# Two adaptive-norm gated attention layers with residuals on one core

A Trainium2 kernel in Tile, and a series of changes to it. Each change is traced through the code, then its result is given.

The kernel runs two attention layers over 256 tokens of width 1024, first with compressed blocks and shifted key blocks, then with a second projection set, and adds each gated result to `X`. Most engine calls go through `Proxy` into `Plan.record`, which notes the bytes each call reads and writes and makes later calls depend on earlier ones that overlap, unless both only read. `plan.issue` then simulates clocks for five engines, picks one ready op at a time, gives its tiles slots out of `tag.free`, and emits the real instructions in that order. Each slot is one pool tile, and the framework adds the semaphores that its access history of that tile calls for. Weights stream in by DMA, and the projection weights are split into high and low parts on the Scalar and Vector engines. Matmuls sum in PSUM tiles such as `ps` and `acc`, which the Scalar and Vector engines then read out.

## The inputs

The reference program's inputs, by name, type and shape:

~~~text
x: float32 [1, 256, 1024]
c: float32 [1, 1024]
positions: int32 [1, 256]
norm_g: float32 [2, 1024]
ada_w: float32 [2, 1024, 3072]
ada_b: float32 [2, 3072]
nsa_w_in: float32 [1, 1024, 3632]
nsa_w_out: float32 [1, 1024, 1024]
nsa_q_norm: float32 [1, 64]
nsa_k_norm: float32 [1, 3, 64]
nsa_cmp_pe: float32 [1, 2, 32, 64]
nsa_cmp_w1: float32 [1, 2, 2048, 256]
nsa_cmp_b1: float32 [1, 2, 256]
nsa_cmp_w2: float32 [1, 2, 256, 64]
nsa_gate_b: float32 [1, 48]
moba_w_in: float32 [1, 1024, 2560]
moba_w_out: float32 [1, 1024, 1024]
moba_q_norm: float32 [1, 64]
moba_k_norm: float32 [1, 64]
~~~

## The kernel

This version passes the check below. Parts that the changes do not touch are left out, as marked.

~~~python
from contextlib import ExitStack, contextmanager, nullcontext
import concourse.bass as bass
import concourse.tile as tile
from concourse import mybir
from concourse._compat import with_exitstack
from concourse.masks import make_identity
from concourse.tensor_handle import PSumTensorHandle, SBTensorHandle
F32 = mybir.dt.float32
F32R = mybir.dt.float32r
BF16 = mybir.dt.bfloat16
I32 = mybir.dt.int32
AF = mybir.ActivationFunctionType
OP = mybir.AluOpType
AX = mybir.AxisListType
P = 128
S = 256
D = 1024
HEADS = 16
KVH = 4
HD = 64
EPS = 1e-6
MASKED = -2e38
INV_FREQ = [float(500000.0 ** (-j / 8.0)) for j in range(8)]
TWO_PI = (6.28125, 0.0019350051879882812, 3.019916050062982e-07)
ROUND = 12582912.0
SIN = [1.0, -1 / 6, 1 / 120, -1 / 5040, 1 / 362880, -1 / 39916800, 1 / 6227020800]
COS = [1.0, -1 / 2, 1 / 24, -1 / 720, 1 / 40320, -1 / 3628800, 1 / 479001600, -1 / 87178291200]
ROW_C, ROW_G, ROW_ADA, ROW_B1, ROW_PE, ROWS = 0, 8, 24, 72, 76, 108
TICK = 10240 / 3
DEEP = 2e4
TILED, LATER, PAUSE, SWITCH = -0.5, 0, 93.0, 440.0
SHORT_ROWS, SMALL, BEHIND, EARLY_RATE = 1.1, 7e4, 5500.0, 348.0
ISSUE, FIRST_BYTE, RATE, LANDED = 450.0, 1500.0, 315.0, 700.0
LATER_BY = []
SHIFT = {i: d for a, b, d in LATER_BY for i in range(a, b + 1)}
HOLD = {}
class Tag:
    def __init__(self, name, pool, n, bufs, dtype, space):
        self.name, self.pool, self.n, self.bufs, self.dtype, self.space = name, pool, n, bufs, dtype, space
        self.tiles, self.slots = [], {}
        self.free = [(0.0, k) for k in range(bufs)]
        self.next = 0
class Plan:
    SEEN = {"T": 197.0, "A": 162.0, "V": 148.0, "G": 200.0, "S": 200.0}
    AHEAD = 250.0
    START = {"T": 1500.0, "A": 790.0, "V": 1500.0, "G": 5800.0, "S": 190.0}
    def __init__(self, nc):
        self.nc = nc
        self.engines = {"T": nc.tensor, "A": nc.scalar, "V": nc.vector, "G": nc.gpsimd, "S": nc.sync}
        self.ops, self.tags, self.tiles, self.history, self.masks = [], {}, {}, {}, {}
        self.level, self.open, self.count = 0, None, 0
        for e in self.engines:
            setattr(self, e, Proxy(self, e))
    def tag(self, name, pool, n, bufs, dtype=F32, space=bass.MemoryType.SB):
        self.tags[name] = Tag(name, pool, n, bufs, dtype, space)
    def tile(self, tag, *dims):
# ... lines 57 to 63 left out
        assert size <= t.n, (tag, dims)
        self.tiles[name] = {"tag": t, "place": len(t.tiles), "left": 0, "slot": None, "end": 0.0}
        t.tiles.append(name)
        ap = handle.ap()[:, :size]
        if len(dims) > 1:
            letters = "abcdef"[:len(dims)]
            ap = ap.rearrange(f"p ({' '.join(letters)}) -> p {' '.join(letters)}", **dict(zip(letters, dims)))
        return ap
    @contextmanager
    def at(self, level):
        before, self.level = self.level, level
        yield
        self.level = before
    @contextmanager
    def group(self, *needs, after=()):
        self.open = self._new(None)
        self.open["needs"] |= {a.tensor.name for a in needs}
        self.open["deps"].update(after)
        yield self.open
        self.open = None
    def _new(self, engine):
        op = {"id": len(self.ops), "engine": engine, "calls": [], "deps": set(), "needs": set(), "cost": 0.0,
              "level": self.level, "end": None, "columns": 0.0}
        self.ops.append(op)
        return op
# ... lines 89 to 103 left out
    def _touch(self, op, ap, write):
# ... lines 105 to 112 left out
        keep = []
        for entry in seen:
            other, w, q0, q1, k = entry
            hit = other != op["id"] and (write or w) and q0 < p1 and p0 < q1 and k & m
            if hit:
                op["deps"].add(other)
            if not (write and other != op["id"] and p0 <= q0 and q1 <= p1 and not k & ~m):
                keep.append(entry)
        keep.append((op["id"], write, p0, p1, m))
        self.history[name] = keep
    def record(self, engine, method, args, kw):
        op = self.open or self._new(engine)
        op["engine"] = op["engine"] or engine
        assert op["engine"] == engine
        aps = [a for a in list(args) + list(kw.values()) if isinstance(a, bass.AP)]
        outs = [aps[0]] + ([kw["accum_out"]] if "accum_out" in kw else [])
        for a in aps:
            if not any(a is o for o in outs):
                self._touch(op, a, False)
        for a in outs:
            self._touch(op, a, True)
        op["calls"].append((method, args, kw))
        op["cost"] += self._cost(engine, method, args, kw, aps)
        if "dma" in method:
            op["bytes"] = self.bytes
        if engine == "T":
            op["mode"] = (aps[1].shape[0], aps[1].shape[-1]) if "tile_position" in kw else None
        return op
    def _cost(self, engine, method, args, kw, aps):
        def free(a):
            n = 1
            for _, k in a.ap[1:]:
                n *= k
            return n
        if "dma" in method:
            self.bytes = free(aps[0]) * aps[0].shape[0] * 4
            if aps[1].shape[-1] <= 128 and self.bytes > 1e5:
                self.bytes *= SHORT_ROWS
            if self.bytes <= 1e5:
                self.bytes += SMALL
            return max(ISSUE, self.bytes / RATE) if engine == "S" else ISSUE
        psum = any(str(a.space).endswith(bass.MemoryType.PSUM) for a in aps)
        n = max(free(a) for a in aps)
        if engine == "T":
            if method == "transpose":
                return 262.0 if aps[1].dtype == F32 else 180.0
            cols = free(aps[2])
            if aps[2].dtype == F32:
                m, rows = free(aps[1]), aps[1].shape[0]
                if "tile_position" in kw and m * rows <= 64 * P:
                    if rows < P:
                        return max(cols * 2.02 * max(32, m) / P, 269.0)
                    return max(cols * 4.03 * max(32, m) / P, 60.0)
                return 2 * max(cols * 2.14, 264.0)
            return max(cols * (1.07 if aps[2].dtype == F32R else 1.0), 264.0)
        if engine == "A":
            return 0.833 * n + (51.0 if psum else 94.0) + 93.0 * sum(isinstance(kw.get(k), bass.AP) for k in ("bias", "scale", "accum_out"))
        if engine == "G":
            return 1.5 * n + 270.0
        if method == "reciprocal":
            return 6.5 * n + 68.0
        fast = not psum and (method == "tensor_copy" or method.startswith("tensor_scalar"))
        pointers = len(aps) - 2 if method.startswith("tensor_scalar") else 0
        return (0.521 if fast else 1.042) * n + 68.0 + 61.0 * pointers
    @staticmethod
    def _safe(tag, k):
        if k not in tag.known:
            held = tag.early | {k}
            end = max(tag.last[h] for h in held)
            tag.known[k] = all(
                sum(a not in held and a not in tag.done for a in tag.alive[b]) + len(held) <= tag.bufs
                for b in range(tag.next, len(tag.tiles)) if b not in held and b not in tag.given and tag.first[b] <= end)
        return tag.known[k]
    @staticmethod
    def _rank(op, e, mode):
        if e == "T" and op["level"] >= 0 and op["mode"] and mode:
            return TILED
        if e == "T" and op["mode"] and op["level"] > 0:
            return op["level"] + LATER
        return op["level"]
    def issue(self, opening=()):
# ... lines 194 to 196 left out
        for op in ops:
            op["wait"] = len(op["deps"])
            for d in op["deps"]:
                after[d].append(op["id"])
# ... lines 201 to 235 left out
        for op in ops:
            op["at"], op["key"] = HOLD.get(op["id"], 0.0), op["id"] + SHIFT.get(op["id"], 0)
            if not op["wait"]:
                ready[op["engine"]].append(op)
        done = 0
        while done < len(ops):
            best = None
            for e, ops_e in ready.items():
# ... lines 244 to 247 left out
                for op in ops_e:
# ... lines 249 to 269 left out
                    found.append((t, self._rank(op, e, mode), op["key"], op))
                    first = t if first is None else min(first, t)
                pick = min(found, key=lambda f: f[:3]) if found else None
                if pick:
                    soon = [f for f in found if f[1] < 0 and f[1] < pick[1] and f[0] <= pick[0] + self.AHEAD
                            and f[0] < pick[0] + pick[3]["cost"]]
                    if soon:
                        pick = min(soon, key=lambda f: (f[1], f[0], f[2]))
                if pick and (best is None or pick[0] < best[0]):
                    best = pick + (e,)
            start, _, _, op, e = best
            ready[e].remove(op)
            for n in op["needs"]:
                t = self.tiles[n]
                if t["slot"] is None:
                    tag = t["tag"]
                    gate = closed.get(tag.name)
                    if gate and not gate["called"]:
                        gate["called"] = True
                        gate["call"]()
                    slot = min(tag.free)
                    tag.free.remove(slot)
                    t["slot"] = slot[1]
                    tag.given.add(t["place"])
                    tag.early.add(t["place"])
                    while tag.next in tag.given:
                        tag.early.discard(tag.next)
                        tag.next += 1
                    tag.known.clear()
            cost = op["cost"]
            if e == "T":
                tick = int(start // TICK)
                if op["mode"] != mode:
                    cost += SWITCH
                mode = op["mode"]
                cost = cost * (1 / 2.4 if tally.get(tick - 1, 0.0) >= 3060.0 else 1 / 1.2)
                tally[tick] = tally.get(tick, 0.0) + op["cost"]
                if (start + cost) // TICK > tick:
                    cost += PAUSE
            end = start + cost
            clock[e] = end
            seen = end + self.SEEN[e]
            if "bytes" in op:
                if e != "S":
                    seen = start + (BEHIND if op["level"] > 0 else 2400.0)
                else:
                    wire = max(wire, start + ISSUE + FIRST_BYTE) + op["bytes"] / (EARLY_RATE if start < 5e4 else RATE)
                    seen = wire + (450.0 if start < 5e4 else LANDED)
                    landings.append(seen)
                    if start < DEEP:
                        clock[e] = max(start + ISSUE, landings[-8] if len(landings) >= 8 else 0.0)
            op["end"], op["begin"] = seen, start
            for n in op["needs"]:
                t = self.tiles[n]
                t["left"] -= 1
                t["end"] = max(t["end"], seen)
                if not t["left"]:
                    t["tag"].free.append((t["end"], t["slot"]))
                    t["tag"].early.discard(t["place"])
                    t["tag"].done.add(t["place"])
                    t["tag"].known.clear()
                    for g in gates:
                        if t["tag"].name in g["for"]:
                            g["left"] -= 1
                            g["end"] = max(g["end"], t["end"])
            for a in after[op["id"]]:
                b = ops[a]
                b["at"] = max(b["at"], end if e == b["engine"] == "T" else seen)
                b["wait"] -= 1
                if not b["wait"]:
                    ready[b["engine"]].append(b)
            for method, args, kw in op["calls"]:
                r = getattr(self.engines[e], method)(*[self._real(a) for a in args],
                                                     **{k: self._real(a) for k, a in kw.items()})
            done += 1
        return max(clock.values())
    def _real(self, a):
        if not isinstance(a, bass.AP) or a.tensor.name not in self.tiles:
            return a
        t = self.tiles[a.tensor.name]
        tag, k = t["tag"], t["slot"]
        if k not in tag.slots:
            pool = tag.pool() if callable(tag.pool) else tag.pool
            tag.slots[k] = pool.tile([P, tag.n], tag.dtype, name=f"{tag.name}_{k}", tag=f"{tag.name}_{k}", bufs=1)
        real = bass.AP(tag.slots[k].tensor, a.offset, a.ap)
        return real if a.dtype == tag.dtype else real.bitcast(a.dtype)
class Proxy:
    def __init__(self, plan, engine):
        self.plan, self.engine = plan, engine
    def __getattr__(self, method):
        return lambda *args, **kw: self.plan.record(self.engine, method, args, kw)
# ... lines 361 to 384 left out
):
    nc = tc.nc
    ctx.enter_context(tc.manual_schedule())
    const = ctx.enter_context(tc.tile_pool(name="const", bufs=1))
    work = ctx.enter_context(tc.tile_pool(name="work", bufs=1))
    psum = ctx.enter_context(tc.tile_pool(name="psum", bufs=1, space=bass.MemoryType.PSUM))
    plan = Plan(nc)
    T, A, V, G, Q = plan.T, plan.A, plan.V, plan.G, plan.S
    tile_of = plan.tile
    FIRST_OF_ALL, URGENT, CHAIN, FILL = -2, -1, 0, 1
    early = {"ctx": tc.tile_pool(name="early", bufs=1)}
    early["pool"] = early["ctx"].__enter__()
    late = {}
    def open_late():
        early["ctx"].__exit__(None, None, None)
        late["pool"] = ctx.enter_context(tc.tile_pool(name="attn", bufs=1))
    KP = 2
    W1_HOME = ("p", "zT")
    SPINS = 8
    START = [("s", 2, 2), ("k", 1), ("s", 4, 2), ("k", 2), ("s", 6, 2), ("k", 3)]
# ... lines 405 to 421 left out
    ATTN = {"qg": (1024, 5, F32R), "zT": (512, 4, F32), "p": (512, 6, F32),
# ... lines 423 to 425 left out
    def rows_of(ap, n):
        return bass.AP(tensor=ap.tensor, offset=ap.offset, ap=[[P, n], [1, P]])
    def row_to_all(ap, off, n):
        return bass.AP(tensor=ap.tensor, offset=ap.offset + off, ap=[[0, P], [1, n]])
    R = tile_of("y", P)[:ROWS - 8]
    RC = tile_of("rot", P)[0:8]
    ROWV = tile_of("y", 432)[0:1]
    PR = tile_of("rs2", 2, P)[0:2]
    X = const.tile([P, 2, D], F32, name="X")
    NB = tile_of("gate", 6, HD)
    GBIAS = const.tile([P, 48], F32, name="GBIAS")
    def row(ap, n):
        return bass.AP(tensor=ap.tensor, offset=ap.offset, ap=[[n, 1], [1, n]])
    with plan.at(FIRST_OF_ALL):
# ... lines 440 to 452 left out
    identF = const.tile([P, P], F32, name="identF")
    make_identity(nc, identF)
    condz = const.tile([P, 8, 32], F32, name="condz")
    nc.gpsimd.memset(condz, 0.0)
    invf = const.tile([P, 8], F32, name="invf")
    for j in range(8):
        nc.gpsimd.memset(invf[:, j:j + 1], INV_FREQ[j])
    selP = const.tile([P, 2], F32, name="selP")
# ... lines 461 to 463 left out
    selC = const.tile([P, 2, KVH, 16], F32, name="selC")
# ... lines 465 to 468 left out
    def keep(sl, pattern, base):
        nc.gpsimd.affine_select(sl, sl, pattern=pattern, base=base, channel_multiplier=1,
                                compare_op=OP.is_ge, fill=MASKED)
    causal = const.tile([P, 3 * P], BF16, name="causal")
    nc.gpsimd.memset(causal, 0.0)
    keep(causal[:, P:2 * P], [[-1, P]], 0)
    maskC = const.tile([P, 2, 16], F32, name="maskC")
# ... lines 476 to 478 left out
    ones = const.tile([P, P], F32, name="ones")
    nc.gpsimd.memset(ones, 1.0)
    identR = const.tile([P, P], F32R, name="identR")
    V.tensor_copy(identR, identF)
    emask = const.tile([P, 2], F32, name="emask")
    V.tensor_reduce(emask, identF.rearrange("p (j e n) -> p e j n", e=2, n=16), axis=AX.XY, op=OP.add)
    RT = const.tile([P, ROWS], F32, name="RT")
    def columns(rows, at):
        n = rows.shape[0]
        t = tile_of("ps", 512)
        T.transpose(t[:, :n], rows, identF[:n, :n])
        V.tensor_copy(RT[:, at:at + n], t[:, :n])
    sg = const.tile([P, 8], F32, name="sg")
# ... lines 492 to 518 left out
        def by(ap):
            return ap.rearrange("p (m h) d -> p m h d", m=nm)
        def tab(ap):
            return ap[:, :, None, :].to_broadcast([q, nm, nh, ap.shape[2]])
# ... lines 523 to 540 left out
    def load(src, tag="raw"):
        t = tile_of(tag, *src.shape[1:])
        with plan.at(CHAIN):
            Q.dma_start(t, src)
        return t
    def piece(w, kp, *cols, tag="raw"):
        t, at = tile_of(tag, KP, sum(n for _, n in cols)), 0
        with plan.at(CHAIN):
            for c0, n in cols:
                Q.dma_start(t[:, :, at:at + n],
                            w[kp * KP * P:(kp + 1) * KP * P, c0:c0 + n].rearrange("(k p) n -> p k n", p=P))
                at += n
        return t
    def parts_of(t, into=None):
        n = t.shape[2]
        hi, lo = into or (tile_of("hi", KP, n), tile_of("lo", KP, n))
        with plan.at(FILL):
            A.copy(hi, t)
            V.tensor_sub(lo, t, hi.bitcast(F32))
        return hi, lo
    def ada_piece(l, kk, c0, n, tag="raw"):
        step = 1024 // n
        return load(bass.AP(tensor=ada_w.tensor, offset=ada_w.offset + (l * D + kk * P) * 3 * D + c0,
                            ap=[[3 * D, P], [P * 3 * D, step], [1, n]]), tag)
# ... lines 565 to 587 left out
    AB = {l: const.tile([P, 2, 8], F32, name=f"AB{l}") for l in range(2)}
    def ada_ss(l, k0, nk, loaded=None):
# ... lines 590 to 610 left out
        V.tensor_add(a_, tv[:, :, 1], RT[:, b + 8:b + 8 + nk])
        V.scalar_tensor_tensor(a_, a_, 1.0, RT[:, ROW_G + 8 * l + k0:ROW_G + 8 * l + k0 + nk], op0=OP.add, op1=OP.mult)
        V.tensor_add(b_, tv[:, :, 0], RT[:, b:b + nk])
    def ada_all():
        acc = tile_of("ps", 512)
        for kk in range(8):
            w = [ada_piece(1, kk, c0, D)[:, 0] for c0 in (0, D)]
            with plan.at(FILL), plan.group():
                for s in range(2):
                    for h in range(2):
                        j = 2 * s + h
                        T.matmul(acc[32 * j:32 * j + 32], condz[:, kk], w[s][:, 512 * h:512 * h + 512],
                                 start=(kk == 0), stop=(kk == 7), tile_position=(0, 32 * j))
            if kk < 7:
                yield
        g = tile_of("row", 512)
        A.copy(g, acc)
        t = tile_of("ps", 512)
# ... lines 629 to 632 left out
        a_, b_ = (AB[1][:, s].rearrange("p (h q) -> p h q", h=2) for s in range(2))
        def rt(at):
            return RT[:, at:at + 8].rearrange("p (h q) -> p h q", h=2)
        V.tensor_add(a_, tv[:, 1], rt(ROW_ADA + 32))
        V.scalar_tensor_tensor(a_, a_, 1.0, rt(ROW_G + 8), op0=OP.add, op1=OP.mult)
        V.tensor_add(b_, tv[:, 0], rt(ROW_ADA + 24))
    gates_of = {}
    def ada_gate(l):
        gate = gates_of[l] = tile_of("gate", D)
        bias = bass.AP(tensor=ada_b.tensor, offset=ada_b.offset + l * 3 * D + 2 * D, ap=[[D, 1], [1, D]])
        G.memset(gate, 0.0)
        Q.dma_start(gate[0:1], bias)
        for kk in range(8):
            w = ada_piece(l, kk, 2 * D, D)[:, 0, :]
            with plan.at(FILL):
                A.activation(w, w, AF.Copy, scale=condz[:, kk, 0:1])
                G.dma_start(gate, w, accum_op=OP.add)
            yield
        for s in range(2):
            t = tile_of("ps", 512)
            with plan.at(FILL):
                T.matmul(t, ones, gate[:, s * 512:(s + 1) * 512], start=True, stop=True)
                A.copy(gate[:, s * 512:(s + 1) * 512], t)
    side = []
    def beside(n=1):
        for _ in range(n):
            while side and next(side[0], side) is side:
                side.pop(0)
    def at_once(steps):
        for _ in steps:
            pass
    HT = const.tile([P, 2, 8, S], F32R, name="HT")
    def h_parts(hv, k0, nk, t0, nt):
        sl = (slice(k0, k0 + nk), slice(t0, t0 + nt))
        hi, lo = HT[:, 0, sl[0], sl[1]], HT[:, 1, sl[0], sl[1]]
        A.copy(hi, hv)
        V.tensor_sub(lo, hv, hi.bitcast(F32))
    def affine(dst, src, l, kt, eng):
        a_, b_ = AB[l][:, 0, kt:kt + 1], AB[l][:, 1, kt:kt + 1]
        if eng is A:
            A.activation(dst, src, AF.Identity, bias=b_, scale=a_)
        else:
            V.tensor_scalar(dst, src, a_, b_, op0=OP.mult, op1=OP.add)
    def x_scaled(m):
        xs = tile_of("n_in", D)
        ss = tile_of("ss", 16)[:, 0:1]
        A.activation(xs, X[:, m, :], AF.Square, accum_out=ss)
        V.tensor_scalar_mul(xs, X[:, m, :], rstd_of(ss, 1, 1.0 / D))
        return xs
    def product(acc, kp, m, w, lhs, first=True):
        hi, lo = w
        n = hi.shape[2]
        for k in range(KP):
            kt = KP * kp + k
            with plan.at(FILL):
                for i, (a, b) in enumerate(((0, hi), (0, lo), (1, hi))):
                    T.matmul(acc[:, :n], lhs(a, kt, m), b[:, k, :],
                             start=(first and kt == 0 and i == 0), stop=(kt == 7 and i == 2), skip_group_check=True)
    def of_h(a, kt, m):
        return HT[:, a, kt, m * P:(m + 1) * P]
    def of_g(a, kt, m):
        return GT[kt][:, a, m * P:(m + 1) * P]
    M0_ALL = [(0, 0), (1, 0), (2, 0), (3, 0), (0, 1), (1, 1), (2, 1), (3, 1)]
    EVEN = [(0, 0), (0, 1), (1, 0), (1, 1), (2, 0), (2, 1), (3, 0), (3, 1)]
    M0_FIRST = [(0, 0), (1, 0), (2, 0), (0, 1), (1, 1), (2, 1), (3, 0), (3, 1)]
    M0_LAST = [(0, 0), (0, 1), (1, 0), (2, 0), (3, 0), (1, 1), (2, 1), (3, 1)]
    def chunk(w, cols, done, lhs=of_h, order=EVEN, spread=0, have=()):
        accs = [tile_of("acc", 512) for _ in range(2)]
        seen, count = dict(have), [0, 0]
        for kp, m in order:
            if kp not in seen:
                seen[kp] = parts_of(piece(w, kp, *cols))
                beside(spread)
            product(accs[m], kp, m, seen[kp], lhs)
            count[m] += 1
            if count[m] == 8 // KP:
                done(m, accs[m])
# ... lines 710 to 729 left out
    def raw_part(dst, n):
        def done(m, acc):
            A.copy(dst[:, m, :], acc[:, 0:n])
        return done
# ... lines 734 to 767 left out
    def qt_tiles():
        return [tile_of("qg", 4, S) for g in range(KVH)]
    def scores(q, kt, g, k0, n, need):
        s = tile_of("ps", 2, 256)
        with plan.group(need):
            for e in range(2):
                T.matmul(s[:, e, 0:n], q[e], kt[:, 0, g, k0:k0 + n], start=(e == 0), stop=False)
                T.matmul(s[:, e, 0:n], q[e], kt[:, 1, g, k0:k0 + n], start=False, stop=(e == 1))
        return s
    def top(dst, src):
        V.tensor_reduce(dst, src, axis=AX.X, op=OP.max, negate=True)
    def masked_top(dst, src, neg, at):
        mask = causal[:, P - at:P - at + src.shape[-1]]
        V.tensor_tensor_reduce(dst, src, mask, -1.0, 3.0e38, op0=OP.add, op1=OP.min, accum_out=neg)
    def exps(dst, bias, total):
        A.activation(dst, dst, AF.Exp, bias=bias, scale=-1.0, accum_out=total)
    def inverse(sm):
        V.tensor_scalar_max(sm, sm, 1e-30)
        V.reciprocal(sm, sm)
    def p_transposed(block):
        pT = []
        for e in range(2):
            t = tile_of("ps", 512)
            with plan.group():
                for j in range(3):
                    T.transpose(t[:, j * P:(j + 1) * P], block(e, j), identF)
            s = tile_of("pT", 384)
            A.copy(s, t[:, 0:384])
            pT.append(s)
        return pT
    def values(o, parts, first):
        with nullcontext() if plan.open else plan.group():
            for n, (v, pT) in enumerate(parts):
                for e in range(2):
                    T.matmul(o[64 * e:64 * e + 64, 0:S], v[0], pT[e][:, 0:S], start=(first and n == 0), stop=False,
                             tile_position=(0, 64 * e))
                for e in range(2):
                    T.matmul(o[64 * e:64 * e + 64, P:S], v[1], pT[e][:, S:S + P], start=False,
                             stop=(n == len(parts) - 1), tile_position=(0, 64 * e))
    GT = {}
    def gated(i, o, zT):
        t = tile_of("g", S)
        V.scalar_tensor_tensor(t, zT, 0.5, o[:, :S], op0=OP.mult, op1=OP.mult)
        if i % 2 == 0:
            pair = tile_of("qg", 2, 2, S)
            GT[i], GT[i + 1] = pair[:, 0], pair[:, 1]
        A.copy(GT[i][:, 0, :], t)
        V.tensor_sub(GT[i][:, 1, :], t, GT[i][:, 0, :].bitcast(F32))
    def x_update(l, m, sl, acc):
        t = tile_of("y", sl.stop - sl.start)
        V.tensor_mul(t, acc, gates_of[l][:, sl])
        V.tensor_add(X[:, m, sl], X[:, m, sl], t)
    loaded, kv_w = {}, {}
    TABLES = 0
    R_AFTER = 0
    def load_stage(what, k0, nk=range(4)):
        if what == "s":
            n = nk * P
            loaded[k0] = [[ada_piece(0, kk, c0, n, "early") for c0 in (k0 * P, D + k0 * P)]
                          for kk in range(0, 8, 1024 // n)]
        else:
            for ci in nk:
                kv_w.setdefault(k0, []).append(piece(w_in, k0, FIRST[ci], tag="early"))
    FIRST = ((1024, 512), (1536, 512), (2048, 512), (0, 256))
    def load_columns(k):
        pieces = []
        for q in range(2):
            t = tile_of("early", 2, 4, P)
            pieces.append([t[:, 0], t[:, 1]])
            for s in range(2):
                with plan.at(CHAIN):
                    Q.dma_start(t[:, s], bass.AP(tensor=ada_w.tensor, offset=ada_w.offset + 4 * q * P * 3 * D + s * D + k * P,
                                                 ap=[[3 * D, P], [P * 3 * D, 4], [1, P]]))
        return pieces
    def load_rows(k):
        a, b = tile_of("early", 1024), tile_of("early", 768)
        rows = slice(k * P, (k + 1) * P)
        with plan.at(CHAIN):
            for c0 in (0, 512):
                Q.dma_start(a[:, c0:c0 + 512], w_in[rows, 1024 + c0:1536 + c0])
            Q.dma_start(b[:, 0:512], w_in[rows, 2048:2560])
            Q.dma_start(b[:, 512:768], w_in[rows, 0:256])
        return a, b
# ... lines 851 to 855 left out
    RT1 = const.tile([P, ROW_ADA + 16], F32, name="RT1")
# ... lines 857 to 882 left out
    KTA = const.tile([P, 2, KVH, 528], F32R, name="KTA")
    VA = const.tile([P, 2, 2, 256], F32, name="VA")
    def tables():
# ... lines 886 to 892 left out
        posf = const.tile([P, 2], F32, name="posf")
        V.tensor_copy(posf, t[:, 0:2])
        rot = const.tile([P, 7, 2, 8], F32, name="rot")
# ... lines 896 to 911 left out
        TCS = const.tile([P, 2, 32], F32, name="TCS")
# ... lines 913 to 923 left out
        NBc = const.tile([64, HD], F32, name="NBc")
        G.tensor_copy(NBc, NB[0:64, 1, :])
        TC = const.tile([P, 3, 2, HD], F32, name="TC")
        TR = const.tile([P, 6, 2, 16], F32, name="TR")
        TS = const.tile([P, 6, 2, 16], F32, name="TS")
# ... lines 929 to 936 left out
    def parts_2d(t, cuts, after=()):
        n = t.shape[1]
        hi, lo = tile_of("hi", n), tile_of("lo", n)
        for c0, c1 in zip(cuts, cuts[1:] + (n,)):
            with plan.at(FILL):
                A.copy(hi[:, c0:c1], t[:, c0:c1])
                with plan.group(after=after):
                    V.tensor_sub(lo[:, c0:c1], t[:, c0:c1], hi[:, c0:c1].bitcast(F32))
        return hi, lo
# ... lines 946 to 994 left out
    KC = [[tile_of("zT", KVH, 2 * HD) for m in range(2)] for kv in range(2)]
    for ci in (1, 2, 0):
        for m in range(2):
            acc = kv_acc[ci][m]
            if ci == 0:
                for kv in range(2):
                    src = acc[:, 256 * kv:256 * kv + 256].rearrange("p (g d) -> p g d", d=HD)
                    A.copy(KC[kv][m].rearrange("p g (a d) -> p g a d", a=2),
                           src[:, :, None, :].to_broadcast([P, KVH, 2, HD]))
            else:
# ... lines 1005 to 1007 left out
    def FLAT_A(m, e, kh):
        return e == 0
    FLAT = [[tile_of("p", 8, KVH, 16) for kh in range(2)] for kv in range(2)]
    for kv in range(2):
        for kh in range(2):
            at = ROW_PE + 16 * kv + 8 * kh
            V.tensor_copy(FLAT[kv][kh][:, :, :, 15], RT[:, at:at + 8][:, :, None].to_broadcast([P, 8, KVH]))
    for kv in range(2):
        for m in range(2):
            t = tile_of("ps", 512)
            with plan.group():
                for g in range(KVH):
                    T.transpose(t[:, g * P:(g + 1) * P], KC[kv][m][:, g, :], identF)
            tv = t.rearrange("p (g u r e) -> p e r g u", g=KVH, r=8, e=2)
            for e in range(2):
                ps = slice(64 * e, 64 * e + 64)
                for kh in range(2):
                    u0, n0 = (0, 8 * m) if kh == 0 else ((1, 0) if m == 0 else (0, 7))
                    nu = 15 - n0 if n0 else 8 - u0
                    to, of = FLAT[kv][kh][ps, :, :, n0:n0 + nu], tv[ps, e, :, :, u0:u0 + nu]
                    A.copy(to, of) if FLAT_A(m, e, kh) else V.tensor_copy(to, of)
    def cmp_steps(hid):
        for kq in range(4):
            w1 = [[load(bass.AP(tensor=nsa_cmp_w1.tensor, offset=nsa_cmp_w1.offset + (kv * 2048 + kq * 512 + k * P) * 256,
                                ap=[[256, P], [P * 256, 2], [1, 256]]), W1_HOME[k // 2]) for kv in range(2)] for k in (0, 2)]
            with plan.at(FILL), plan.group():
                for k in range(4):
                    for kv in range(2):
                        T.matmul(hid[64 * kv:64 * kv + 64, 0:256],
                                 FLAT[kv][kq // 2][:, 4 * (kq % 2) + k].rearrange("p g n -> p (g n)"), w1[k // 2][kv][:, k % 2, :],
                                 start=(kq == 0 and k == 0), stop=(kq == 3 and k == 3), tile_position=(0, 64 * kv))
            if kq < 3:
                yield
    hid = tile_of("ps", 512)
    side += [cmp_steps(hid), ada_all(), ada_gate(0)]
    QT = qt_tiles()
    gates = const.tile([P, 2, HEADS, 3], F32, name="gates")
    def q_and_gates(m, acc):
        A.copy(raw_q[:, m, 256:512], acc[:, 0:256])
        gl = tile_of("tiny", HEADS, 3)
        glf = gl.rearrange("p h i -> p (h i)")
        V.tensor_add(glf, acc[:, 256:304], GBIAS)
        A.activation(glf, glf, AF.Tanh, scale=0.5)
        V.tensor_scalar(gates[:, m, :, 0:2], gl[:, :, 0:3:2], 0.5, 0.5, op0=OP.mult, op1=OP.add)
        V.tensor_scalar(gates[:, m, :, 2], gl[:, :, 1], 0.5, 0.5, op0=OP.mult, op1=OP.add)
    chunk(w_in, ((256, 256), (2560, 48)), q_and_gates, spread=1)
    make_q(raw_q, 0, QT, 0)
    hidS = tile_of("g", 256)
    A.copy(hidS, hid[:, 0:256])
    hidT = tile_of("ps", 2, 2, 64)
    with plan.group():
        for cc in range(2):
            T.transpose(hidT[:, cc].rearrange("p v n -> p (v n)"), hidS[:, cc * P:(cc + 1) * P], identF)
    u = tile_of("pcT", 2, 2, 64)
    w2 = tile_of("pc", 2, 2, HD)
    Q.dma_start(w2, nsa_cmp_w2[0].rearrange("v (c p) d -> p v c d", p=P))
# ... lines 1064 to 1069 left out
    V.tensor_mul(s1, uf, uf)
    V.tensor_scalar(s1, s1, 0.044715, 1.0, op0=OP.mult, op1=OP.add)
    V.tensor_mul(s1, s1, uf)
    A.activation(s1, s1, AF.Tanh, scale=0.7978845608028654)
    V.tensor_scalar(s1, s1, 0.5, 0.5, op0=OP.mult, op1=OP.add)
    V.tensor_mul(uf, uf, s1)
# ... lines 1076 to 1082 left out
    kcm = const.tile([64, 96], F32, name="kcm")
    V.tensor_copy(kcm, cmp_ps[0:64, 0:96])
    TCc = const.tile([64, HD], F32, name="TCc")
    TSc = const.tile([64, 16], F32, name="TSc")
# ... lines 1087 to 1090 left out
    kcy = const.tile([64, 1, HD], F32, name="kcy")
# ... lines 1092 to 1103 left out
    Vbd = const.tile([P, 2, P], F32, name="Vbd")
# ... lines 1105 to 1121 left out
    pcT, ov = {}, {}
    def compressed(hf):
        s = tile_of("ps", 2, 8, 2, 16)
        pc = tile_of("pc", 2, 8, 16)
# ... lines 1126 to 1148 left out
    def pair_a(i):
# ... lines 1150 to 1168 left out
        for m in range(2):
            V.scalar_tensor_tensor(sm[:, m], sm[:, m], 1e30, gates[:, m, 2 * i:2 * i + 2, 1:3], op0=OP.min, op1=OP.mult)
        V.tensor_mul(ps[0], ps[0], sm[:, 0, :, :, None].to_broadcast([P, 2, 2, P]))
        for r in (1, 0):
            p = ps[2 - r]
            for e in range(2):
                V.tensor_scalar_mul(p[:, e, 0], p[:, e, 0], sm[:, 1, e, r:r + 1])
        p0, p1 = ps[0], (ps[2], ps[1])
        pT = []
        for r in (1, 0):
            def block(e, b):
                if b == 0:
                    return p0[:, e, r]
                k = (b - 1) if r == 1 else (2 - b)
                return p1[r][:, e, 0, k * P:(k + 1) * P]
            pT.insert(0, p_transposed(block))
        if j_ % 2 == 0:
            with plan.group():
                for j in range(j_, j_ + 2):
                    ov[hf, j] = tile_of("ps", 512)
                    T.matmul(ov[hf, j][:, 0:S], Vbd[32 * j:32 * j + 32, hf], pcT[hf][32 * j:32 * j + 32],
                             start=True, stop=False, tile_position=(32 * j, 0))
        o = ov[hf, j_]
        vs = slice(g * HD, (g + 1) * HD)
        values(o, [([VA[:, m, 1 - r, vs] for m in range(2)], pT[r]) for r in (1, 0)], False)
        gated(i, o, zT[i])
    for i in range(8):
        if i % 4 == 0:
            compressed(i // 4)
        pair_a(i)
        next(z_later, None)
        beside(3 if i < 6 else 1)
    squares = [tile_of("ss", 16) for m in range(2)]
    def x_part(l, m, sl, acc):
        x_update(l, m, sl, acc)
        k = sl.start // 256
        A.activation(tile_of("y", sl.stop - sl.start), X[:, m, sl], AF.Square, accum_out=squares[m][:, k:k + 1])
    def next_h(m):
        ss, xs = squares[m], tile_of("n_in", D)
        V.tensor_add(ss[:, 4:5], ss[:, 0:1], ss[:, 2:3])
        if m in FINE:
            V.tensor_add(ss[:, 4:5], ss[:, 4:5], ss[:, 3:4])
        r = rstd_of(ss[:, 4:5], 1, 1.0 / D)
        hv = tile_of("n_out", 8, P)
        for q in range(4):
            sl = slice(256 * q, 256 * q + 256)
            if q:
                A.activation(xs[:, sl], X[:, m, sl], AF.Copy, scale=r)
            else:
                V.tensor_scalar_mul(xs[:, sl], X[:, m, sl], r)
            t = tile_of("ps", 2, P)
            with plan.group():
                for k in range(2):
                    T.transpose(t[:, k, :], xs[:, (2 * q + k) * P:(2 * q + k + 1) * P], identF)
            for k in range(2):
                affine(hv[:, 2 * q + k], t[:, k], 1, 2 * q + k, (V, A)[k or q > 1])
            h_parts(hv[:, 2 * q:2 * q + 2], 2 * q, 2, m * P, P)
    def out_products(w, done, fine, between=None):
        accs = {}
        for ch in range(2):
            for m in range(2):
                halves = 2 if ch and m in fine else 1
                n = 512 // halves
                accs[m, ch] = [(slice(n * h, n * h + n), tile_of("ps" if ch else "acc", n)) for h in range(halves)]
        ws = {}
        for kps, m in (((0,), 0), ((0,), 1), ((1,), 0), ((1,), 1), ((2, 3), 0), ((2, 3), 1)):
            if kps == (2, 3) and m == 1 and between:
                between()
            for ch in range(2):
                for kp in kps:
                    if (kp, ch) not in ws:
                        ws[kp, ch] = parts_of(piece(w, kp, (512 * ch, 512)))
                for sl, acc in accs[m, ch]:
# ... lines 1242 to 1245 left out
    FINE = (0,)
    def done_a(m, sl, acc):
        with plan.at(URGENT if m else FIRST_OF_ALL):
            x_part(0, m, sl, acc)
            if sl.stop == D:
                next_h(m)
    KTF = KTA.rearrange("p a g k -> p (a g k)")[:, 0:4096].rearrange("p (s k n) -> p s k n", s=4, k=KP)
    KVB = ((1024, 512),)
    at_hand = {}
    def first_parts():
        homes = [(KTF[:, 0], KTF[:, 1]), (KTF[:, 2], KTF[:, 3]),
                 (tile_of("n_parts", KP, 512), tile_of("n_parts", KP, 512)),
                 (tile_of("qg", KP, 512), tile_of("qg", KP, 512))]
        for kp in range(4):
            at_hand[kp] = parts_of(piece(m_in, kp, *KVB), homes[kp])
    out_products(w_out, done_a, FINE, first_parts)
    assert not side
    KTB = KTA.rearrange("p a g k -> p (a g k)")[:, 0:2048].rearrange("p (a g k) -> p a g k", a=2, g=KVH)
    VB = VA.rearrange("p m r v -> p (m r v)")[:, 0:512].rearrange("p (m v) -> p m v", m=2)
    raw_k = tile_of("n_in", 1, 2, 256)
    def kvb_done(m, acc):
        A.copy(raw_k[:, 0, m, :], acc[:, 0:256])
        A.copy(VB[:, m, :], acc[:, 256:512])
    chunk(m_in, KVB, kvb_done, order=M0_ALL, have=at_hand)
    make_k(raw_k, (5,), KTB, (0, P))
    QT = qt_tiles()
# ... lines 1272 to 1299 left out
    def values_b(pairs):
        os = [tile_of("ps", 512) for _ in pairs]
        with plan.group():
            for o, (i, pT) in zip(os, pairs):
                values(o, [([VB[:, m, i // 2 * HD:(i // 2 + 1) * HD] for m in range(2)], pT)], True)
        for o, (i, _) in zip(os, pairs):
            gated(i, o, zT[i])
# ... lines 1307 to 1313 left out
    def done_b(m, sl, acc):
        x_update(1, m, sl, acc)
        Q.dma_start(out[0, m * P:(m + 1) * P, sl], X[:, m, sl])
    out_products(m_out, done_b, (1,))
    t_end = plan.issue([(list(ATTN), ["early"], open_late)])
_INS = ['x', 'c', 'positions', 'norm_g', 'ada_w', 'ada_b', 'nsa_w_in', 'nsa_w_out', 'nsa_q_norm', 'nsa_k_norm',
        'nsa_cmp_pe', 'nsa_cmp_w1', 'nsa_cmp_b1', 'nsa_cmp_w2', 'nsa_gate_b',
        'moba_w_in', 'moba_w_out', 'moba_q_norm', 'moba_k_norm']
_OUTS = [((1, 256, 1024), 'float32')]
def kernel(**inputs):
# ... lines 1324 to 1330 left out
    for name in _INS:
        a = _np.ascontiguousarray(inputs[name])
        arrays[f"in_{name}_dram"] = a
        args.append(nc.dram_tensor(f"in_{name}_dram", a.shape, _mybir.dt.from_np(a.dtype), kind="ExternalInput").ap())
    for i, (shape, dtype) in enumerate(_OUTS):
        dt = _mybir.dt.from_np(_np.dtype(dtype))
        args.append(nc.dram_tensor(f"out_{i}_dram", shape, dt, kind="ExternalOutput").ap())
# ... lines 1338 to 1342 left out
~~~

## The check

Each version is built for the chip and then run in the instruction-level simulator with its race detector on. The run must end, and the outputs must be finite and agree with the reference within bounds. A version can fail by a data race (a PSUM bank conflict among them), a semaphore race, a deadlock, NaN or inf, wrong values, a read of memory that it has not written, or a refusal by the build. The simulator fills memory that was never written with NaN and refuses most reads of bytes that still belong to an earlier tile. Tile gives a tile its slot at its first write; tiles of one tag take their slots in the order in which the code first writes them, while other ready work may be reordered; a deadlock over slots is found when the kernel is built.

## Change 1, to the kernel above

~~~diff
--- before.py
+++ after.py
@@ -1032,10 +1032,11 @@
                                 ap=[[256, P], [P * 256, 2], [1, 256]]), W1_HOME[k // 2]) for kv in range(2)] for k in (0, 2)]
             with plan.at(FILL), plan.group():
                 for k in range(4):
-                    for kv in range(2):
-                        T.matmul(hid[64 * kv:64 * kv + 64, 0:256],
-                                 FLAT[kv][kq // 2][:, 4 * (kq % 2) + k].rearrange("p g n -> p (g n)"), w1[k // 2][kv][:, k % 2, :],
-                                 start=(kq == 0 and k == 0), stop=(kq == 3 and k == 3), tile_position=(0, 64 * kv))
+                    for j in range(4):
+                        kv, half = divmod(j, 2)
+                        flat = FLAT[kv][kq // 2][:, 4 * (kq % 2) + k].rearrange("p g n -> p (g n)")
+                        T.matmul(hid[32 * j:32 * j + 32, 0:256], flat[:, 32 * half:32 * half + 32], w1[k // 2][kv][:, k % 2, :],
+                                 start=(kq == 0 and k == 0), stop=(kq == 3 and k == 3), tile_position=(0, 32 * j))
             if kq < 3:
                 yield
     hid = tile_of("ps", 512)
~~~

The change splits each 64-row matmul into `hid` in `cmp_steps` into two 32-row matmuls, placed at `tile_position=(0, 32 * j)`. Two things are to be checked: whether each 32-partition quarter of `hid` gets the `flat` columns and the `w1` piece that belong to it, and whether a quarter's `start` matmul clears written-bits only where no other quarter's sum is held.

`divmod(j, 2)` turns j = 0, 1, 2, 3 into (kv, half) = (0, 0), (0, 1), (1, 0), (1, 1). `flat` has 4 * 16 = 64 columns, and a matmul puts column i of its stationary operand into output row i. Row 32 * j + i therefore comes from column 32 * half + i of `FLAT[kv]`. Since 32 * j = 64 * kv + 32 * half, that is the row this column has in the kernel above. The moving operand `w1[k // 2][kv][:, k % 2, :]` follows the same kv, so every quarter gets its own piece.

`start` holds only for kq = 0, k = 0, once for each j. The Trainium skill's PSUM page gives the cleared region as the 2 KiB bank times the 32-partition quadrants written. Output j is exactly quadrant j, so four starts clear four disjoint regions. The 15 later matmuls of each j find their own bits set and add. The four are column tiles on disjoint partitions, which that page lets share a bank at one time. `A.copy(hidS, hid[:, 0:256])` reads complete 16-term sums.

Verdict: it passes the check.

Result: the version passed the check.

## Change 2, to the kernel above

This one passes the check and is taken as given; some later changes start from it.

~~~diff
--- before.py
+++ after.py
@@ -31,9 +31,25 @@
 TILED, LATER, PAUSE, SWITCH = -0.5, 0, 93.0, 440.0
 SHORT_ROWS, SMALL, BEHIND, EARLY_RATE = 1.1, 7e4, 5500.0, 348.0
 ISSUE, FIRST_BYTE, RATE, LANDED = 450.0, 1500.0, 315.0, 700.0
-LATER_BY = []
+LATER_BY = [
+    (109, 110, -64), (255, 255, 155), (307, 310, -51), (316, 317, -56), (330, 330, 298), (350, 350, 26),
+    (404, 404, -523), (418, 418, -148), (458, 458, 188), (564, 564, 165), (575, 575, 105), (581, 582, 328),
+    (590, 591, 340), (592, 593, 157), (642, 642, 137), (656, 657, -300), (670, 670, -135), (769, 769, -427),
+    (773, 773, -171), (796, 796, -102), (826, 826, -43), (853, 856, -25), (880, 880, 210), (883, 884, -96),
+    (886, 886, -96), (999, 999, -31), (1001, 1003, -92), (1004, 1005, -26), (1020, 1020, -107), (1027, 1027, 99),
+    (1030, 1031, 164), (1042, 1042, -53), (1046, 1046, 311), (1085, 1085, -83), (1090, 1090, 40), (1112, 1116, -127),
+    (1118, 1120, -96), (1122, 1125, -108), (1129, 1129, -284), (1268, 1268, -48), (1270, 1270, -191),
+    (1294, 1294, -82), (1295, 1298, -309), (1301, 1302, -136), (1418, 1423, -294), (1823, 1826, -396),
+    (1835, 1835, 117), (1848, 1848, 80), (1850, 1850, 121), (1865, 1865, 132), (1870, 1870, 104), (1917, 1917, 72),
+    (1963, 1964, 313), (1970, 1970, -194), (1972, 1972, -191), (1989, 1989, 241), (2002, 2002, 64), (2014, 2014, 133),
+    (2016, 2016, 149), (2083, 2083, 241), (2274, 2274, -138), (2279, 2279, -44), (2295, 2295, 224), (2479, 2479, 324),
+]
 SHIFT = {i: d for a, b, d in LATER_BY for i in range(a, b + 1)}
-HOLD = {}
+HOLD = {
+    120: 16500, 167: 22100, 305: 52600, 312: 37600, 383: 32300, 385: 34800, 390: 48600, 395: 51100, 499: 79600,
+    503: 79600, 951: 114700, 1239: 173400, 1371: 179400, 1543: 193600, 1558: 197000, 1625: 208400, 1715: 225000,
+    1717: 227500, 1746: 205600, 2238: 273000,
+}
 class Tag:
     def __init__(self, name, pool, n, bufs, dtype, space):
         self.name, self.pool, self.n, self.bufs, self.dtype, self.space = name, pool, n, bufs, dtype, space
@@ -302,7 +318,7 @@
                 if op["mode"] != mode:
                     cost += SWITCH
                 mode = op["mode"]
-                cost = cost * (1 / 2.4 if tally.get(tick - 1, 0.0) >= 3060.0 else 1 / 1.2)
+                cost = cost * (1 / 2.4 if start > DEEP or tally.get(tick - 1, 0.0) >= 3060.0 else 1 / 1.2)
                 tally[tick] = tally.get(tick, 0.0) + op["cost"]
                 if (start + cost) // TICK > tick:
                     cost += PAUSE
@@ -645,8 +661,7 @@
         for kk in range(8):
             w = ada_piece(l, kk, 2 * D, D)[:, 0, :]
             with plan.at(FILL):
-                A.activation(w, w, AF.Copy, scale=condz[:, kk, 0:1])
-                G.dma_start(gate, w, accum_op=OP.add)
+                V.scalar_tensor_tensor(gate, w, condz[:, kk, 0:1], gate, op0=OP.mult, op1=OP.add)
             yield
         for s in range(2):
             t = tile_of("ps", 512)
~~~

## Change 3, on top of change 2

~~~diff
--- before.py
+++ after.py
@@ -318,7 +318,7 @@
                 if op["mode"] != mode:
                     cost += SWITCH
                 mode = op["mode"]
-                cost = cost * (1 / 2.4 if start > DEEP or tally.get(tick - 1, 0.0) >= 3060.0 else 1 / 1.2)
+                cost = cost * (1 / 2.4 if tally.get(tick - 1, 0.0) >= 3060.0 else 1 / 1.2)
                 tally[tick] = tally.get(tick, 0.0) + op["cost"]
                 if (start + cost) // TICK > tick:
                     cost += PAUSE
@@ -1217,7 +1217,7 @@
     def x_part(l, m, sl, acc):
         x_update(l, m, sl, acc)
         k = sl.start // 256
-        A.activation(tile_of("y", sl.stop - sl.start), X[:, m, sl], AF.Square, accum_out=squares[m][:, k:k + 1])
+        A.activation(tile_of("y", sl.stop - sl.start), X[:, m, sl], AF.Square, scale=D ** -0.5, accum_out=squares[m][:, k:k + 1])
     def next_h(m):
         ss, xs = squares[m], tile_of("n_in", D)
         V.tensor_add(ss[:, 4:5], ss[:, 0:1], ss[:, 2:3])
~~~

The change drops the `start > DEEP` clause from the planner's matmul clock and adds `scale=D ** -0.5` to the `Square` activation in `x_part`. Two things are to be checked: whether the sums in `squares` reach `rstd_of` in `next_h` on the scale that its `1.0 / D` argument expects, and whether the re-timed order still gives every tile a slot.

`done_a` calls `x_part`, whose `AF.Square` activation fills `squares[m][:, k:k + 1]` through `accum_out`. ACTIVATE computes func(scale * in + bias), so with `scale=D ** -0.5` = 1/32 each term is x * x / 1024. `next_h` adds these columns and calls `rstd_of(ss[:, 4:5], 1, 1.0 / D)`. `x_scaled` makes the same call on a `Square` sum taken without a scale, so the `1.0 / D` argument is what turns a raw sum into a mean. Here the division by 1024 happens twice. For a mean square of 1 the root is taken of about 1/1024, against which `EPS` = 1e-6 is small, and r comes out about 32 times too large.

The clock clause alters only `cost` in the planner. Ops still wait for `wait` to reach 0, and `_safe` counts tiles against `tag.bufs` without reading a clock, so the slots hold.

`xs` carries the factor 32 through `affine` into `HT`. `kvb_done` copies `acc[:, 256:512]` straight into `VB`, so the second layer's values are scaled wrongly, and `x_update` adds them into the output.

Verdict: it gives wrong values.

Result: the version gave wrong values.

~~~text
output 0 (1, 256, 1024): relative error 7.026e+02 (under 2e-2 is asked for); farthest at (0, 29, 568): 206705.6875 for 171.63009643554688
~~~

## Change 4, on top of change 2

~~~diff
--- before.py
+++ after.py
@@ -318,7 +318,7 @@
                 if op["mode"] != mode:
                     cost += SWITCH
                 mode = op["mode"]
-                cost = cost * (1 / 2.4 if start > DEEP or tally.get(tick - 1, 0.0) >= 3060.0 else 1 / 1.2)
+                cost = cost * (1 / 2.4 if tally.get(tick - 1, 0.0) >= 3060.0 else 1 / 1.2)
                 tally[tick] = tally.get(tick, 0.0) + op["cost"]
                 if (start + cost) // TICK > tick:
                     cost += PAUSE
@@ -810,15 +810,17 @@
             A.copy(s, t[:, 0:384])
             pT.append(s)
         return pT
-    def values(o, parts, first):
+    def values(o, parts, first, last=True):
         with nullcontext() if plan.open else plan.group():
             for n, (v, pT) in enumerate(parts):
-                for e in range(2):
-                    T.matmul(o[64 * e:64 * e + 64, 0:S], v[0], pT[e][:, 0:S], start=(first and n == 0), stop=False,
-                             tile_position=(0, 64 * e))
-                for e in range(2):
-                    T.matmul(o[64 * e:64 * e + 64, P:S], v[1], pT[e][:, S:S + P], start=False,
-                             stop=(n == len(parts) - 1), tile_position=(0, 64 * e))
+                for j in range(4):
+                    T.matmul(o[32 * j:32 * j + 32, 0:S], v[0][:, j % 2 * 32:j % 2 * 32 + 32], pT[j // 2][:, 0:S],
+                             start=(first and n == 0), stop=False, tile_position=(0, 32 * j),
+                             skip_group_check=not first)
+                for j in range(4):
+                    T.matmul(o[32 * j:32 * j + 32, P:S], v[1][:, j % 2 * 32:j % 2 * 32 + 32], pT[j // 2][:, S:S + P],
+                             start=False, stop=(last and n == len(parts) - 1), tile_position=(0, 32 * j),
+                             skip_group_check=not first)
     GT = {}
     def gated(i, o, zT):
         t = tile_of("g", S)
@@ -1047,10 +1049,11 @@
                                 ap=[[256, P], [P * 256, 2], [1, 256]]), W1_HOME[k // 2]) for kv in range(2)] for k in (0, 2)]
             with plan.at(FILL), plan.group():
                 for k in range(4):
-                    for kv in range(2):
-                        T.matmul(hid[64 * kv:64 * kv + 64, 0:256],
-                                 FLAT[kv][kq // 2][:, 4 * (kq % 2) + k].rearrange("p g n -> p (g n)"), w1[k // 2][kv][:, k % 2, :],
-                                 start=(kq == 0 and k == 0), stop=(kq == 3 and k == 3), tile_position=(0, 64 * kv))
+                    for j in range(4):
+                        kv, half = divmod(j, 2)
+                        flat = FLAT[kv][kq // 2][:, 4 * (kq % 2) + k].rearrange("p g n -> p (g n)")
+                        T.matmul(hid[32 * j:32 * j + 32, 0:256], flat[:, 32 * half:32 * half + 32], w1[k // 2][kv][:, k % 2, :],
+                                 start=(kq == 0 and k == 0), stop=(kq == 3 and k == 3), tile_position=(0, 32 * j))
             if kq < 3:
                 yield
     hid = tile_of("ps", 512)
@@ -1199,10 +1202,11 @@
             pT.insert(0, p_transposed(block))
         if j_ % 2 == 0:
             with plan.group():
+                both = tile_of("ps", 2, S)
                 for j in range(j_, j_ + 2):
-                    ov[hf, j] = tile_of("ps", 512)
-                    T.matmul(ov[hf, j][:, 0:S], Vbd[32 * j:32 * j + 32, hf], pcT[hf][32 * j:32 * j + 32],
-                             start=True, stop=False, tile_position=(32 * j, 0))
+                    ov[hf, j] = both[:, j - j_]
+                    T.matmul(ov[hf, j], Vbd[32 * j:32 * j + 32, hf], pcT[hf][32 * j:32 * j + 32],
+                             start=(j == j_), stop=False, tile_position=(32 * j, 0), skip_group_check=True)
         o = ov[hf, j_]
         vs = slice(g * HD, (g + 1) * HD)
         values(o, [([VA[:, m, 1 - r, vs] for m in range(2)], pT[r]) for r in (1, 0)], False)
~~~

The change splits the `hid` and `values` matmuls into 32-row tiles, puts two `ov` accumulators in one `ps` tile, `both`, and drops the `start > DEEP` clause. Two things are to be checked: whether the single `start` on `both` leaves written-bits that make both halves sum correctly, and whether `gated` reads one half in order with the matmuls that write the other.

`both` is 2 * 256 fp32 in each partition, 2 KiB, which is one bank. The matmul with `start=(j == j_)` true clears the bits of the whole bank on the four quadrants it writes. The second half finds clear bits and overwrites, and `values` then adds with `start=False` in 32-row column tiles on disjoint quadrants. The bits are right for both halves.

`gated` reads `o[:, :S]` on the Vector engine while the next pair's `values` writes the other 256 columns from the Tensor engine. These are different engines on one bank, which the framework's bank-level dependencies serialise.

The two `ov` matmuls themselves remain. For j = 0 and 1 their stationary operands are `Vbd[0:32, hf]` and `Vbd[32:64, hf]`, row tiles 0 and 32, and each output covers all 128 partitions of `both`. One `plan.group()` emits them back to back on one engine with no wait between. Row tiles of one tiling mode run concurrently in the array, and the Trainium skill's PSUM page says two of them writing one bank and quadrant collide. At 256 columns this is a hardware error.

Verdict: it fails with a data race.

Result: the version failed with a data race.

~~~text
PsumBankConflict: PSUM bank conflict (core 0): PE WRITE(ps_3_207) and the earlier PE WRITE(ps_3_207) both use PSUM bank 3, partitions 0-31, and nothing orders them: the earlier instruction is PE instruction #720 and engine PE is only synchronized with PE instructions through #707. PSUM collision: two Tensor Engine matmuls from different row tiles (stationary operands at SBUF partitions 0 and 32, tiling mode 32x128) write the same PSUM bank quadrant (partitions 0-127 and 0-127) without ordering. The PE array runs different row tiles of one tiling mode concurrently; on trn2 this is NRT error 1004 (PSUM_COLLISION) at 4 or more fp32 columns per matmul and silently wrong sums at 1-2 columns. Order the two with a semaphore wait, or put them on different banks. (neuron-cc's scheduler fences such pairs, in a pass concourse does not run; Tile serializes the accesses to each PSUM bank.)
[cut]
~~~

## Change 5, on top of change 2

~~~diff
--- before.py
+++ after.py
@@ -318,7 +318,7 @@
                 if op["mode"] != mode:
                     cost += SWITCH
                 mode = op["mode"]
-                cost = cost * (1 / 2.4 if start > DEEP or tally.get(tick - 1, 0.0) >= 3060.0 else 1 / 1.2)
+                cost = cost * (1 / 2.4 if tally.get(tick - 1, 0.0) >= 3060.0 else 1 / 1.2)
                 tally[tick] = tally.get(tick, 0.0) + op["cost"]
                 if (start + cost) // TICK > tick:
                     cost += PAUSE
@@ -1047,10 +1047,11 @@
                                 ap=[[256, P], [P * 256, 2], [1, 256]]), W1_HOME[k // 2]) for kv in range(2)] for k in (0, 2)]
             with plan.at(FILL), plan.group():
                 for k in range(4):
-                    for kv in range(2):
-                        T.matmul(hid[64 * kv:64 * kv + 64, 0:256],
-                                 FLAT[kv][kq // 2][:, 4 * (kq % 2) + k].rearrange("p g n -> p (g n)"), w1[k // 2][kv][:, k % 2, :],
-                                 start=(kq == 0 and k == 0), stop=(kq == 3 and k == 3), tile_position=(0, 64 * kv))
+                    for j in range(4):
+                        kv, half = divmod(j, 2)
+                        flat = FLAT[kv][kq // 2][:, 4 * (kq % 2) + k].rearrange("p g n -> p (g n)")
+                        T.matmul(hid[32 * j:32 * j + 32, 0:256], flat[:, 32 * half:32 * half + 32], w1[k // 2][kv][:, k % 2, :],
+                                 start=(kq == 0 and k == 0), stop=(kq == 3 and k == 3), tile_position=(0, 32 * j))
             if kq < 3:
                 yield
     hid = tile_of("ps", 512)
~~~

The change splits the `hid` matmuls in `cmp_steps` into four 32-row tiles and drops the `start > DEEP` clause from the planner's matmul clock. Two things are to be checked: whether each quarter of `hid` sums its own `flat` half and `w1` piece from its own `start`, and whether `issue`, with the same `LATER_BY` and `HOLD`, gives every tile a slot.

j = 0 to 3 gives (kv, half) = (0, 0), (0, 1), (1, 0), (1, 1). Output rows 32 * j to 32 * j + 31 take columns 32 * half to 32 * half + 31 of the 64-column `flat` of that kv, and 32 * j = 64 * kv + 32 * half keeps each column at its former row. `w1[k // 2][kv]` follows kv. Each j has 16 matmuls, and only kq = 0, k = 0 has `start`. It clears the bank on the quadrants written, which is quadrant j alone, so the other three sums keep their bits. Column tiles on disjoint partitions may share a bank.

Each kq step is still one `plan.group()`, so op ids, and with them the entries of `LATER_BY` and `HOLD`, name the same ops. Its price stays 4 * 258 = 2 * 516 per k; only `op["mode"]` becomes (128, 32). Mode and the clock clause move times and picks, never `wait`. `_safe` compares tile counts with `tag.bufs` and reads no clock, and `_real` keeps one `bufs=1` pool tile per slot number, so the slots suffice.

Verdict: it passes the check.

Result: the version passed the check.

## Change 6, on top of change 1

~~~diff
--- before.py
+++ after.py
@@ -645,8 +645,7 @@
         for kk in range(8):
             w = ada_piece(l, kk, 2 * D, D)[:, 0, :]
             with plan.at(FILL):
-                A.activation(w, w, AF.Copy, scale=condz[:, kk, 0:1])
-                G.dma_start(gate, w, accum_op=OP.add)
+                V.scalar_tensor_tensor(gate, w, condz[:, kk, 0:1], gate, op0=OP.mult, op1=OP.add)
             yield
         for s in range(2):
             t = tile_of("ps", 512)
@@ -795,15 +794,17 @@
             A.copy(s, t[:, 0:384])
             pT.append(s)
         return pT
-    def values(o, parts, first):
+    def values(o, parts, first, last=True):
         with nullcontext() if plan.open else plan.group():
             for n, (v, pT) in enumerate(parts):
-                for e in range(2):
-                    T.matmul(o[64 * e:64 * e + 64, 0:S], v[0], pT[e][:, 0:S], start=(first and n == 0), stop=False,
-                             tile_position=(0, 64 * e))
-                for e in range(2):
-                    T.matmul(o[64 * e:64 * e + 64, P:S], v[1], pT[e][:, S:S + P], start=False,
-                             stop=(n == len(parts) - 1), tile_position=(0, 64 * e))
+                for j in range(4):
+                    T.matmul(o[32 * j:32 * j + 32, 0:S], v[0][:, j % 2 * 32:j % 2 * 32 + 32], pT[j // 2][:, 0:S],
+                             start=(first and n == 0), stop=False, tile_position=(0, 32 * j),
+                             skip_group_check=not first)
+                for j in range(4):
+                    T.matmul(o[32 * j:32 * j + 32, P:S], v[1][:, j % 2 * 32:j % 2 * 32 + 32], pT[j // 2][:, S:S + P],
+                             start=False, stop=(last and n == len(parts) - 1), tile_position=(0, 32 * j),
+                             skip_group_check=not first)
     GT = {}
     def gated(i, o, zT):
         t = tile_of("g", S)
@@ -1185,10 +1186,11 @@
             pT.insert(0, p_transposed(block))
         if j_ % 2 == 0:
             with plan.group():
+                both = tile_of("ps", 2, S)
                 for j in range(j_, j_ + 2):
-                    ov[hf, j] = tile_of("ps", 512)
-                    T.matmul(ov[hf, j][:, 0:S], Vbd[32 * j:32 * j + 32, hf], pcT[hf][32 * j:32 * j + 32],
-                             start=True, stop=False, tile_position=(32 * j, 0))
+                    ov[hf, j] = both[:, j - j_]
+                    T.matmul(ov[hf, j], Vbd[32 * j:32 * j + 32, hf], pcT[hf][32 * j:32 * j + 32],
+                             start=(j == j_), stop=False, tile_position=(32 * j, 0), skip_group_check=True)
         o = ov[hf, j_]
         vs = slice(g * HD, (g + 1) * HD)
         values(o, [([VA[:, m, 1 - r, vs] for m in range(2)], pT[r]) for r in (1, 0)], False)
~~~

The change sums `gate` with a Vector `scalar_tensor_tensor`, splits the `values` matmuls into 32-row tiles, and puts two `ov` accumulators in one `ps` tile, `both`. Two things are to be checked: whether one `start` on `both` gives both halves the right written-bits for the sums in `values`, and whether the in-place sums into `gate` follow its memset and bias DMA.

`both` holds 2 * 256 fp32 per partition, one 2 KiB bank. The matmul for j = j_ carries the only `start`, which clears the bits of that bank on all four quadrants. The one for j_ + 1 then overwrites columns 256 to 511, and the `start=False` matmuls of `values` add to set bits in either half. The bits would serve.

The memset, the bias DMA and the eight `V.scalar_tensor_tensor(gate, ...)` calls all write `gate`, and in `_touch` a write hits every overlapping access still kept in `history`. The sums follow both and one another.

What breaks is how the pair into `both` is placed. `Vbd[0:32, hf]` and `Vbd[32:64, hf]` start at partitions 0 and 32, which puts them into row tiles 0 and 32 (`tile_position=(32 * j, 0)` only matches that), while each output spans partitions 0 to 127 of one bank. One `plan.group()` issues them consecutively on the Tensor engine, with no semaphore wait between. The Trainium skill's TensorE page has such tiles start about 4 ns apart, and 256 columns take over 100 ns, so both write every quadrant of the bank together, a PSUM collision.

Verdict: it fails with a data race.

Result: the version failed with a data race.

~~~text
PsumBankConflict: PSUM bank conflict (core 0): PE WRITE(ps_0_152) and the earlier PE WRITE(ps_0_152) both use PSUM bank 0, partitions 0-31, and nothing orders them: the earlier instruction is PE instruction #695 and engine PE is only synchronized with PE instructions through #680. PSUM collision: two Tensor Engine matmuls from different row tiles (stationary operands at SBUF partitions 0 and 32, tiling mode 32x128) write the same PSUM bank quadrant (partitions 0-127 and 0-127) without ordering. The PE array runs different row tiles of one tiling mode concurrently; on trn2 this is NRT error 1004 (PSUM_COLLISION) at 4 or more fp32 columns per matmul and silently wrong sums at 1-2 columns. Order the two with a semaphore wait, or put them on different banks. (neuron-cc's scheduler fences such pairs, in a pass concourse does not run; Tile serializes the accesses to each PSUM bank.)
[cut]
~~~

## Change 7, on top of change 2

~~~diff
--- before.py
+++ after.py
@@ -318,7 +318,7 @@
                 if op["mode"] != mode:
                     cost += SWITCH
                 mode = op["mode"]
-                cost = cost * (1 / 2.4 if start > DEEP or tally.get(tick - 1, 0.0) >= 3060.0 else 1 / 1.2)
+                cost = cost * (1 / 2.4 if tally.get(tick - 1, 0.0) >= 3060.0 else 1 / 1.2)
                 tally[tick] = tally.get(tick, 0.0) + op["cost"]
                 if (start + cost) // TICK > tick:
                     cost += PAUSE
@@ -1199,10 +1199,11 @@
             pT.insert(0, p_transposed(block))
         if j_ % 2 == 0:
             with plan.group():
+                both = tile_of("ps", 2, S)
                 for j in range(j_, j_ + 2):
-                    ov[hf, j] = tile_of("ps", 512)
-                    T.matmul(ov[hf, j][:, 0:S], Vbd[32 * j:32 * j + 32, hf], pcT[hf][32 * j:32 * j + 32],
-                             start=True, stop=False, tile_position=(32 * j, 0))
+                    ov[hf, j] = both[:, j - j_]
+                    T.matmul(ov[hf, j], Vbd[32 * j:32 * j + 32, hf], pcT[hf][32 * j:32 * j + 32],
+                             start=(j == j_), stop=False, tile_position=(32 * j, 0), skip_group_check=True)
         o = ov[hf, j_]
         vs = slice(g * HD, (g + 1) * HD)
         values(o, [([VA[:, m, 1 - r, vs] for m in range(2)], pT[r]) for r in (1, 0)], False)
~~~

The change puts two `ov` accumulators in the halves of one `ps` tile, `both`, with one `start` between them, and drops the planner's `start > DEEP` clause. Two things are to be checked: whether the unchanged matmuls of `values`, which set no `skip_group_check`, continue a group valid for either half, and whether the second half's first matmul finds its written-bits clear.

`pair_a` calls `values(o, ..., False)`, so all its matmuls have `start=False` and add where the written-bit is set. The two `ov` matmuls set the bits of columns 0 to 255 and 256 to 511 on all partitions. A `stop=True` after one half clears no written-bits, since the Trainium skill's PSUM page finds no effect of that flag on hardware. By the bits, either half continues its sum.

The matmul with `start=(j == j_)` true clears the bits of the whole 2 KiB bank on the four quadrants it writes. The second half's first matmul therefore finds clear bits and overwrites.

That second matmul is the trouble, ahead of any `values` matmul on either half. For j = 0 and 1, `Vbd[0:32, hf]` and `Vbd[32:64, hf]` start at partitions 0 and 32 and so lie in row tiles 0 and 32, which `tile_position=(32 * j, 0)` only matches, and both outputs span 128 partitions of `both`, one bank. They are consecutive calls of one `plan.group()`, with no semaphore between. The array runs different row tiles of one tiling mode concurrently, so two streams of 256 columns write the same bank and quadrants at once. The same page measures this as a collision error.

Verdict: it fails with a data race.

Result: the version failed with a data race.

~~~text
PsumBankConflict: PSUM bank conflict (core 0): PE WRITE(ps_5_245) and the earlier PE WRITE(ps_5_245) both use PSUM bank 5, partitions 0-31, and nothing orders them: the earlier instruction is PE instruction #659 and engine PE is only synchronized with PE instructions through #643. PSUM collision: two Tensor Engine matmuls from different row tiles (stationary operands at SBUF partitions 0 and 32, tiling mode 32x128) write the same PSUM bank quadrant (partitions 0-127 and 0-127) without ordering. The PE array runs different row tiles of one tiling mode concurrently; on trn2 this is NRT error 1004 (PSUM_COLLISION) at 4 or more fp32 columns per matmul and silently wrong sums at 1-2 columns. Order the two with a semaphore wait, or put them on different banks. (neuron-cc's scheduler fences such pairs, in a pass concourse does not run; Tile serializes the accesses to each PSUM bank.)
[cut]
~~~
